# A change to a kernel

A Trainium2 kernel in Tile for eight cores. Each change is traced through the code before it is run; then its result is given, and at the end why.

## The inputs

From the reference program:

~~~python
D_MODEL = 1024
BATCH = 1
SEQ = 2048
DEPTH = 1
D_PLE = 256
GRID_W = 64
D_NA = D_MODEL // 2
NA_HEADS = 8
NA_HEAD_DIM = D_NA // NA_HEADS
NA_WIN_H = 8
NA_WIN_W = 16
NA_QBLOCK_W = 16
NA_KBLOCK_W = 32
NA_BIAS_H = 2 * NA_WIN_H - 1
NA_BIAS_W = 2 * NA_WIN_W - 1
D_ML = D_MODEL - D_NA
ML_HEADS = 4
ML_HEAD_DIM = D_ML // ML_HEADS
ML_CONV = 5
ML_CHUNK = 128
N_GATES = 4 * ML_HEADS
D_IN = 3 * D_NA + 4 * D_ML + N_GATES
D_MIX = D_NA + D_ML
N_GROUPS = 4
EXPERTS_PER_GROUP = 8
N_EXPERTS = N_GROUPS * EXPERTS_PER_GROUP
TOP_K = 2
D_EXPERT = 512
MOE_BLOCK = 128
EPS = 1e-6
NEG_INF = -1e30
kernel_name = 'hybrid_na2d_mlstm_hmoe_encoder'
_drawn_inputs = setup_float32
def setup_float32(seed: int = 0) -> dict:
    key = jax.random.key(0)
    ks = jax.random.split(key, 26)
    f32 = jnp.float32
    def nrm(k, shape, scale):
        return jax.random.normal(k, shape, f32) * scale
    def gain(k, shape):
        return 1.0 + nrm(k, shape, 0.02)
    f_bias = jnp.linspace(3.0, 6.0, ML_HEADS, dtype=f32)
    b_gate = jnp.concatenate([
        nrm(ks[2], (DEPTH, ML_HEADS), 0.1),
        f_bias + nrm(ks[3], (DEPTH, ML_HEADS), 0.1),
        nrm(ks[4], (DEPTH, ML_HEADS), 0.1),
        f_bias + nrm(ks[5], (DEPTH, ML_HEADS), 0.1)], axis=-1)
    return {
        'x': nrm(ks[0], (BATCH, SEQ, D_MODEL), 1.0),
        'p': nrm(ks[1], (DEPTH, BATCH, SEQ, D_PLE), 1.0),
        'w_in': nrm(ks[6], (DEPTH, D_MODEL, D_IN), D_MODEL ** -0.5),
        'b_gate': b_gate,
        'conv_w': nrm(ks[7], (DEPTH, ML_CONV, 2 * D_ML), ML_CONV ** -0.5),
        'conv_b': nrm(ks[8], (DEPTH, 2 * D_ML), 0.02),
        'rpb': nrm(ks[9], (DEPTH, NA_HEADS, NA_BIAS_H, NA_BIAS_W), 0.1),
        'g_na': gain(ks[10], (DEPTH, D_NA)),
        'g_ml': gain(ks[11], (DEPTH, D_ML)),
        'w_out': nrm(ks[12], (DEPTH, D_MIX, D_MODEL), D_MIX ** -0.5),
        'g_mix': gain(ks[13], (DEPTH, D_MODEL)),
        'g_moe': gain(ks[14], (DEPTH, D_MODEL)),
        'w_route_group': nrm(ks[15], (DEPTH, D_MODEL, N_GROUPS), D_MODEL ** -0.5),
        'b_route_group': nrm(ks[16], (DEPTH, N_GROUPS), 0.01),
        'w_route_expert': nrm(ks[17], (DEPTH, D_MODEL, N_EXPERTS), D_MODEL ** -0.5),
        'b_route_expert': nrm(ks[18], (DEPTH, N_EXPERTS), 0.01),
        'w_exp_gate': nrm(ks[19], (DEPTH, N_EXPERTS, D_MODEL, D_EXPERT), D_MODEL ** -0.5),
        'w_exp_up': nrm(ks[20], (DEPTH, N_EXPERTS, D_MODEL, D_EXPERT), D_MODEL ** -0.5),
        'w_exp_down': nrm(ks[21], (DEPTH, N_EXPERTS, D_EXPERT, D_MODEL), D_EXPERT ** -0.5),
        'g_ple': gain(ks[22], (DEPTH, D_MODEL)),
        'w_ple': nrm(ks[23], (DEPTH, D_PLE, D_MODEL), D_PLE ** -0.5),
        'w_ple_gate': nrm(ks[24], (DEPTH, D_MODEL, D_MODEL), D_MODEL ** -0.5),
        'g_final': gain(ks[25], (D_MODEL,)),
    }
def setup_float32(seed=0):
    import zlib
    import numpy as np
    out = dict(_drawn_inputs(seed))
    spreads = {}
    factors = {'conv_b': 5.146,
     'g_na': 8.677,
     'g_ml': 16.028,
     'b_route_group': 29.642,
     'b_route_expert': 15.853,
     'g_ple': 64.0,
     'g_final': 7.855,
     'g_moe': 4.965}
    for name, (base, spread) in spreads.items():
        noise = np.random.default_rng([zlib.crc32(name.encode()), seed]).standard_normal(out[name].shape)
        drawn = base * np.exp(spread * noise) if base else spread * noise
        out[name] = jnp.asarray(drawn.astype(out[name].dtype))
    for name, factor in factors.items():
        out[name] = (out[name] * factor).astype(out[name].dtype)
    return out
def setup_inputs():
    return {k: jnp.asarray(v).astype(jnp.bfloat16) for k, v in setup_float32(0).items()}
~~~

## The kernel

This version passes the check below. Parts that the changes do not touch are left out, as marked.

~~~python
import math
from contextlib import ExitStack
import numpy as np
import ml_dtypes
import concourse.bass as bass
from concourse import mybir
from concourse.masks import make_identity
from concourse.kernels.custom_comms.mesh import tile_mesh_allgather_device, tile_mesh_einops_device, MESH_ALLTOALL_FLAT_PATTERN
dt = mybir.dt
AF = mybir.ActivationFunctionType
OP = mybir.AluOpType
AX = mybir.AxisListType
BF, F16, F32, F32R, I32 = dt.bfloat16, dt.float16, dt.float32, dt.float32r, dt.int32
NPBF = ml_dtypes.bfloat16
GRP = [list(range(8))]
# ... lines 16 to 24 left out
def _np_consts():
# ... lines 26 to 29 left out
    for rt, R in enumerate((0, 8, 24)):
        for ct, j in enumerate((0, 1, 3)):
            kr0 = KR0[R // 8]
            for n in range(16):
                for l in range(32):
                    kr, kc = kr0 + n, KB[j] + l
                    r, cc = R + qr, 16 * j + qc
                    rs = np.clip(r - 4, 0, 24)
                    cs = np.clip(cc - 8, 0, 48)
# ... lines 39 to 48 left out
def kernel(tc, ins, outs, dbg=None):
    nc = tc.nc
    out = outs[0]
    consts = _np_consts()
    pid = nc.partition_id()
    head = pid // 2
# ... lines 55 to 67 stand in the diff
    utab = dram("utab", [23, 64], BF)
    es = ExitStack()
    with es:
        cst = es.enter_context(tc.tile_pool(name="cst", bufs=1))
        ps = es.enter_context(tc.psum_pool(name="ps", bufs=1))
        keep = es.enter_context(tc.tile_pool(name="keep", bufs=1))
        def big(d=F32, n=512):
            return ps.tile([128, n], d, name="pbig", tag="big", bufs=4)
        def ptr(d=BF, n=1024):
            return ps.tile([128, n], d, name="ptr", tag="tr", bufs=2)
        def psm(p, n, d=F32):
# ... lines 79 to 88 stand in the diff
        def load_x(j):
# ... lines 90 to 109 stand in the diff
        V.tensor_copy(idb[:], idf[:])
        idh = cst.tile([128, 128], F16, name="idh")
        V.tensor_copy(idh[:], idf[:])
        onesf = cst.tile([128, 128], F32, name="onesf")
        V.memset(onesf[:], 1.0)
        mhalf = cst.tile([128, 16], F32, name="mhalf")
        V.memset(mhalf[:], -0.5)
        iof = cst.tile([128, 128], F32, name="iof")
        G.iota(iof[:], pattern=[[1, 128]], base=0, channel_multiplier=0, allow_small_or_imprecise_dtypes=True)
        tokid = cst.tile([128, 16], F32, name="tokid")
        G.iota(tokid[:], pattern=[[128, 16]], base=1, channel_multiplier=1, allow_small_or_imprecise_dtypes=True)
        def rsqrt_mean(dst, src, n, cols):
# ... lines 122 to 186 stand in the diff
        for a in range(2):
            for k in range(5):
                G.tensor_scalar(cdg[:, a, k, :], idf[:], cw[:, a, k:k + 1], None, OP.mult)
        zq = Z.tile([128, 2, 2052], F32R, name="zq")
        V.memset(zq[:, :, 0:2].bitcast(F32), 0.0)
        V.memset(zq[:, :, 2050:2052].bitcast(F32), 0.0)
        def conv(blk):
            lo = blk * 512
            for a in range(2):
                pcv = big()
                for k in range(5):
                    T.matmul(pcv[:], cdg[:, a, k, :], zq[:, a, lo + k:lo + k + 512], start=k == 0, stop=k == 4)
                th2 = Z.tile([128, 512], F32, name="th2", tag="th2", bufs=2)
                S.activation(th2[:], pcv[:], AF.Tanh, scale=0.5, bias=cbh[:, a:a + 1])
                G.tensor_scalar(th2[:], th2[:], 1.0, None, OP.add)
                V.scalar_tensor_tensor((qml, kml)[a][:, lo:lo + 512], pcv[:], cw[:, a, 5:6], th2[:], OP.add, OP.mult)
# ... lines 203 to 206 left out
        def na_tables():
            nc.scalar.dma_start(bias[:], nc.inline_tensor(consts["namask"], name="namask").ap().rearrange("p (a n l) -> p a n l", a=9, n=16))
            zt = Z.tile([23, 64], BF, name="zt")
            V.memset(zt[:], 0.0)
            nc.sync.dma_start(utab, zt[:])
            nc.sync.dma_start(utab[4:19, 16:47], ins["rpb"][0][bass.ds(pid, 1)].rearrange("o a b -> (o a) b"))
            Ur = Z.tile([128, 768], BF, name="Ur")
            for qr in range(8):
                src = bass.AP(utab.tensor, utab.offset + qr * 64, [[1, 16], [64, 16], [1, 48]])
                (nc.sync if qr % 2 else nc.scalar).dma_start(Ur[qr * 16:(qr + 1) * 16].rearrange("p (n l) -> p n l", n=16), src)
            Jb = Z.tile([128, 128], BF, name="Jb")
            nc.sync.dma_start(Jb[:], nc.inline_tensor(consts["flip"], name="flip").ap())
            U = Z.tile([128, 16, 48], BF, name="U")
            for hf in range(2):
                pu = big()
                T.matmul(pu[:, 0:384], Jb[:], Ur[:, hf * 384:(hf + 1) * 384], start=True, stop=True)
                V.tensor_copy(U[:, hf * 8:hf * 8 + 8, :], pu[:, 0:384].rearrange("p (n l) -> p n l", n=8))
            for rt in range(3):
                for ct in range(3):
                    r0 = 4 if rt == 0 else 0
                    nr = 12 if rt != 1 else 16
                    c0 = (16, 8, 0)[ct]
                    bt = bias[:, rt * 3 + ct, 0:nr, :]
                    G.tensor_tensor(bt, bt, U[:, r0:r0 + nr, c0:c0 + 32], OP.add)
        def vtiles(blk):
            for g in (2 * blk, 2 * blk + 1):
                pt = psm(128, 256, F16)
                for j in range(4):
                    T.transpose(pt[:, j * 64:(j + 1) * 64], vB[:, g, j, :], idh[0:64, 0:64])
                S.copy(Vt[:, g, :, :], pt[:].rearrange("p (j d) -> p j d", j=4))
        kv = kT[:].rearrange("p (r c) -> p r c", c=64)
        def na_group(R8, j):
            nr, kr0 = NR[R8], KR0[R8]
            n = nr * 32
            rt = (0, 1, 1, 2)[R8]
            ct = (0, 1, 1, 2)[j]
            pS = big()
            T.matmul(pS[:, :n], idb[:], bias[:, rt * 3 + ct, 0:nr, :], start=True, stop=False)
# ... lines 245 to 251 stand in the diff
            V.reciprocal(rc[:], sm[:])
            pt = ptr(F16, 512)
# ... lines 254 to 260 stand in the diff
                T.matmul(po[:], PT[:, t * 128:(t + 1) * 128], Vt[:, kr0 // 4 + t, j, :], start=t == 0, stop=t == nk - 1)
            os_ = NA.tile([128, 64], F32, name="os_", tag="os_", bufs=3)
            S.activation(os_[:], po[:], AF.Copy, scale=rc[:, 0:1])
# ... lines 264 to 271 stand in the diff
                stats(xt[:], ms[:, j:j + 1])
                pt = ptr(BF, 1024)
                for k in range(8):
                    T.transpose(pt[:, k * 128:(k + 1) * 128], xt[:, k * 128:(k + 1) * 128], idb[:])
                dst = aT[:, :, jj * 128:(jj + 1) * 128]
                src = pt[:].rearrange("p (k t) -> p k t", k=8)
                if jj % 2:
                    S.copy(dst, src)
                else:
                    V.tensor_copy(dst, src)
                if j + 4 < 16:
                    load_x(j + 4)
            b4 = slice(blk * 4, blk * 4 + 4)
            rsqrt_mean(rs[:, b4], ms[:, b4], 1024, 4)
            prb = big()
            for jj in range(4):
                j = blk * 4 + jj
# ... lines 289 to 296 stand in the diff
                for k in range(8):
                    T.matmul(pz[:], wA[:, k, m * 128:(m + 1) * 128], aT[:, k, :], start=k == 0, stop=k == 7)
                if m == 0:
                    bl = "p (r j c) -> p j r c"
                    qb = qT[:, t0:t0 + 512].rearrange("p (j r c) -> p j r c", j=4, r=8)
                    for jb in range(4):
                        V.scalar_tensor_tensor(qb[:, jb], pz[0:64, :].rearrange(bl, r=8, j=4)[:, jb], 0.125, rb[0:64, :].rearrange(bl, r=8, j=4)[:, jb], OP.mult, OP.mult)
                    V.tensor_tensor(kT[:, t0:t0 + 512], pz[64:128, :], rb[64:128, :], OP.mult)
                elif m == 3:
                    V.tensor_tensor(vT[:, t0:t0 + 512], pz[:], rb[:], OP.mult)
                    vr = vT[0:64, t0:t0 + 512].rearrange("p (r c) -> p r c", c=64)
                    for jb in range(4):
# ... lines 309 to 355 stand in the diff
            for d in range(2):
                for a, t in enumerate((GI, GF)):
                    for hh in range(1):
# ... lines 359 to 379 stand in the diff
            V.tensor_tensor_scan(bb[F_, :], onesf[F_, :], lf[F_, :], 0.0, OP.mult, OP.add)
            V.tensor_tensor_scan(bb[R_, ::-1], onesf[R_, :], lf[R_, ::-1], 0.0, OP.mult, OP.add)
# ... lines 382 to 388 stand in the diff
            V.tensor_copy(tot[F_, 1:2], pm[F_, 127:128])
            V.tensor_copy(tot[R_, 1:2], pm[R_, 0:1])
# ... lines 391 to 402 stand in the diff
            V.tensor_tensor_scan(mnew[:, 0:16], mr[:, 0:16], gr[:, 0:16], 0.0, OP.max, OP.add)
            V.tensor_tensor_scan(mnew[:, 32:48][:, ::-1], mr[:, 32:48][:, ::-1], gr[:, 32:48][:, ::-1], 0.0, OP.max, OP.add)
            V.tensor_copy(R3[:, 0, 1:16], mnew[:, 0:15])
            V.tensor_copy(R3[:, 0, 32:47], mnew[:, 33:48])
            V.tensor_tensor(R3[:, 1, :], gr, mnew[:], OP.subtract)
# ... lines 408 to 421 stand in the diff
                T.transpose(pcol[:, a * 48:(a + 1) * 48], t[:], idf[0:48, 0:48])
            V.tensor_copy(col[:].rearrange("p a b -> p (a b)"), pcol[:])
            V.tensor_tensor(ww[:, 0, :], col[:, 0, :], bc[:, 1, :], OP.add)
            V.tensor_tensor(ww[:, 1, :], bc[:, 0, :], col[:, 2, :], OP.subtract)
            V.tensor_tensor(ww[:, 2, :], col[:, 1, :], col[:, 2, :], OP.add)
# ... lines 427 to 432 stand in the diff
                pt = psm(128, 256, F16)
                for c in range(4):
                    c16 = g * 4 + c
                    T.transpose(pt[:, c * 64:(c + 1) * 64], vT[64:128, c16 * 128:(c16 + 1) * 128], idh[64:128, 64:128])
                S.copy(Va[:, g * 4:g * 4 + 4, 0:64], pt[:].rearrange("p (j d) -> p j d", j=4))
                pt = ptr(F16, 512)
# ... lines 439 to 462 left out
            B2 = mix.enter_context(tc.tile_pool(name="B2", bufs=1))
            num = B2.tile([128, 2, 16, 65], F32, name="num")
# ... lines 465 to 498 left out
            for j in range(4):
                na_group(3, j)
            a2a(na_rcv.rearrange("a b c -> (a b c)"), na_snd.rearrange("a b c -> (a b c)"))
            for g in range(1, 4):
                ml_group(g)
            dn = B2.tile([128, 2, 16], F32, name="dn")
            S.activation(dn[:], num[:, :, :, 64], AF.Abs)
            V.tensor_tensor(dn[:], dn[:], ww[:, 2, :].rearrange("p (a b) -> p a b", a=3)[:, 0:3:2, :], OP.max)
# ... lines 507 to 515 stand in the diff
        D = dst_.enter_context(tc.tile_pool(name="D", bufs=1))
        def bcast(pool, name, ap, n):
            t = pool.tile([128, n], BF, name=name)
            nc.scalar.dma_start(t[:], ap.partition_broadcast(128))
# ... lines 520 to 543 left out
        for k in range(8):
            if k % 2:
                S.copy(w_out[:, k], w_ob[:, k])
            else:
                G.tensor_copy(w_out[:, k], w_ob[:, k])
# ... lines 549 to 556 stand in the diff
            S.activation(junk[:], src, AF.Square, accum_out=m[:])
            r = C.tile([128, 1], F32, name="rs_" + tag, tag="rs_" + tag, bufs=2)
            rsqrt_mean(r[:], m[:], 1024, 1)
            return r
# ... lines 561 to 567 stand in the diff
            S.activation(sq[:], yn[h][:], AF.Square)
            ss = D.tile([128, 8], F32, name="ss", tag="ss", bufs=2)
            V.tensor_reduce(ss[:], sq[:], axis=AX.X, op=OP.add)
            r8 = D.tile([128, 8], F32, name="r8", tag="r8", bufs=2)
            rsqrt_mean(r8[:], ss[:], 64, 8)
            V.tensor_tensor(yn[h][:], yn[h][:], r8[:].unsqueeze(2).to_broadcast([128, 8, 64]), OP.mult)
            G.tensor_tensor(yn[h][:].rearrange("p a b -> p (a b)"), yn[h][:].rearrange("p a b -> p (a b)"), g_na[:], OP.mult)
# ... lines 575 to 584 left out
        def project(h, src, k0):
            pt = ptr(F32, 512)
# ... lines 587 to 598 left out
        V.tensor_tensor(sig_o[:], sig_o[:], g_ml[:].unsqueeze(1).to_broadcast([128, 2, 512]), OP.mult)
        wrt = D.tile([128, 8, 36], F32, name="wrt")
        V.tensor_tensor(wrt[:], wrs[:], gm8[:].unsqueeze(2).to_broadcast([128, 8, 36]), OP.mult)
        jtab = C.tile([128, 2, 32], F32, name="jtab")
        gtab = C.tile([128, 32], F32, name="gtab")
# ... lines 604 to 609 stand in the diff
            project(h, ym[h], 4)
            for n in range(2):
                V.tensor_tensor(h1[:, h, n * 512:(n + 1) * 512], pz[h][n][:], own[:, h, n * 512:(n + 1) * 512], OP.add)
# ... lines 613 to 619 stand in the diff
                for k in range(4):
                    T.transpose(pt[:, k * 128:(k + 1) * 128], h1[:, h, (q * 4 + k) * 128:(q * 4 + k + 1) * 128], idf[:])
                S.copy(hT[:, q * 4:q * 4 + 4, :].rearrange("p k t -> p (k t)"), pt[:])
            pl = psm(128, 36)
            for k in range(8):
# ... lines 625 to 631 stand in the diff
        def sc(name, n=1):
            return C.tile([128, 2, n], F32, name=name)
        lgg, lge = lg[:, :, 0:4], lg[:, :, 4:36]
        lem = sc("lem", 32)
        gm = sc("gm")
        V.tensor_reduce(gm[:], lgg, axis=AX.X, op=OP.max)
        pen = sc("pen", 4)
        V.tensor_tensor(pen[:], lgg, gm[:].to_broadcast([128, 2, 4]), OP.is_equal)
        V.tensor_scalar(pen[:], pen[:], 1.0, BIG, OP.subtract, OP.mult)
        for h in range(2):
            V.tensor_tensor(lem[:, h].rearrange("p (a b) -> p a b", a=4), lge[:, h].rearrange("p (a b) -> p a b", a=4), pen[:, h].unsqueeze(2).to_broadcast([128, 4, 8]), OP.add)
# ... lines 643 to 659 stand in the diff
        V.tensor_tensor(eg[:], lgg, gm[:].to_broadcast([128, 2, 4]), OP.subtract)
        S.activation(eg[:], eg[:], AF.Exp)
        V.tensor_reduce(sg[:], eg[:], axis=AX.X, op=OP.add)
# ... lines 663 to 665 left out
        S.activation(ee[:], dd[:], AF.Exp)
# ... lines 667 to 678 left out
        C2 = es.enter_context(tc.tile_pool(name="C2", bufs=1))
        pp = C2.tile([128, 2, 1024], BF, name="pp")
        w_pg = C2.tile([128, 8, 1024], BF, name="w_pg")
        Mx = es.enter_context(ExitStack())
        M = Mx.enter_context(tc.tile_pool(name="M", bufs=1))
# ... lines 684 to 694 left out
        for h in range(2):
            pt = ptr(BF, 1024)
            for k in range(2):
                T.transpose(pt[:, k * 128:(k + 1) * 128], pin[:, h, k * 128:(k + 1) * 128], idb[:])
            pT = M.tile([128, 2, 128], BF, name="pT", tag="pT", bufs=2)
            S.copy(pT[:].rearrange("p k t -> p (k t)"), pt[:, 0:256])
            for n in range(2):
                pq = big()
# ... lines 703 to 714 stand in the diff
        pf = psm(128, 128)
        mkf = mk[:].rearrange("p g t -> p (g t)")
        T.matmul(pf[:, 0:64], trib[:], mkf, start=True, stop=True)
        T.matmul(pf[:, 64:128], oneb[:], mkf, start=True, stop=True)
        pft = M.tile([128, 2, 4, 16], F32, name="pft")
# ... lines 720 to 786 left out
        def moe_xt(X):
            XT = M.tile([128, 8, 128], BF, name="XT", tag="XT", bufs=3)
            pt = ptr(BF, 1024)
# ... lines 790 to 793 left out
        def moe_gu(XT, er):
# ... lines 795 to 800 left out
            hid = M.tile([128, 512], BF, name="hid", tag="hid", bufs=2)
            V.tensor_tensor(hid[:], pu_[:], sl[:], OP.mult)
            return hid
        def moe_ht(hid, n):
            pt2 = ptr(BF, 512)
            for k in range(4):
                T.transpose(pt2[:, k * 128:(k + 1) * 128], hid[:, k * 128:(k + 1) * 128], idb[:])
# ... lines 808 to 813 stand in the diff
                T.matmul(pq[:], hT_[:, k, :], Wd[:, bass.ds(er, 1), k, n * 512:(n + 1) * 512].rearrange("p o f -> p (o f)"), start=k == 0, stop=k == 3)
            Y = M.tile([128, 512], BF, name="Y", tag="Y", bufs=3)
            if i % 2:
# ... lines 817 to 823 stand in the diff
        XTs = [moe_xt(Xs[0])]
        hids, hTs = [], []
        for i in range(NT_STATIC):
            if i + 1 < NT_STATIC:
                XTs.append(moe_xt(Xs[i + 1]))
            if i + 3 < NT_STATIC:
                Xs.append(moe_in(ix[:, 0, i + 3:i + 4]))
# ... lines 831 to 849 left out
        Mx.close()
        E = es.enter_context(tc.tile_pool(name="E", bufs=1))
        for n in range(2):
            for h in range(2):
                for a in range(2):
                    Yg = E.tile([128, 512], BF, name="Yg", tag="Yg", bufs=4)
# ... lines 856 to 886 stand in the diff
~~~

## The check

Each version is built for the chip and then run in the instruction-level simulator with its race detector on. The run must end, and the outputs must be finite and agree with the reference within bounds. A version can fail by a data race, a semaphore race, a deadlock, NaN or inf, wrong values, a read of memory that it has not written, or a refusal by the build. The simulator fills memory that was never written with NaN and refuses most reads of bytes that still belong to an earlier tile. Tile gives a tile its slot at its first write; tiles of one tag take their slots in the order in which the code first writes them, while other ready work may be reordered; a deadlock over slots is found when the kernel is built.

## Change 1, to the kernel above

~~~diff
--- before.py
+++ after.py
@@ -55,13 +55,10 @@
     V, S, G, T = nc.vector, nc.scalar, nc.gpsimd, nc.tensor
     def dram(name, shape, d):
         return nc.dram_tensor(name, shape, d).ap()
-    gat_in = dram("gat_in", [16, 256], F32)
     gat_all = dram("gat_all", [8, 16, 256], F32)
     na_snd = dram("na_snd", [8, 256, 64], F32)
     na_rcv = dram("na_rcv", [8, 256, 64], F32)
-    ml_snd = dram("ml_snd", [8, 256, 64], F32)
-    ml_rcv = dram("ml_rcv", [8, 256, 64], F32)
-    t_snd = [dram("t_snd%d" % h, [128, 1024], BF) for h in range(2)]
+    ml_rcv = dram("ml_rcv", [8, 128, 128], F32)
     t_all = dram("t_all", [2, 1024, 1024], BF)
     e_buf = [dram("e_buf%d" % n, [2048, 512], BF) for n in range(2)]
     e_rcv = [dram("e_rcv%d" % n, [2048, 512], BF) for n in range(2)]
@@ -79,10 +76,18 @@
             return ps.tile([p, n], d, name="psm", tag="sm", bufs=2)
         def a2a(dst, src):
             tile_mesh_einops_device(tc, dst, src, rearrange=MESH_ALLTOALL_FLAT_PATTERN, replica_groups=GRP)
+        def share(dst, src, **how):
+            with tc.collective(replica_groups=GRP, shared_outs=[dst], sems=1) as cl:
+                (recv,) = cl.sems
+                n = cl.remote_dma_broadcast_einops(dst, src, remote_sem=recv, **how)
+                cl.wait_inc(recv, n, acquire=[dst])
         x_in, w_in = ins["x"][0], ins["w_in"][0]
         mix = es.enter_context(ExitStack())
         A = mix.enter_context(tc.tile_pool(name="A", bufs=1))
         NA = mix.enter_context(tc.tile_pool(name="NA", bufs=1))
+        GT = mix.enter_context(tc.tile_pool(name="GT", bufs=1))
+        ow = ExitStack()
+        OW = ow.enter_context(tc.tile_pool(name="OW", bufs=1, side="right"))
         zs = mix.enter_context(ExitStack())
         Z = zs.enter_context(tc.tile_pool(name="Z", bufs=1))
         xts = {}
@@ -90,20 +95,29 @@
             xts[j] = Z.tile([128, 1024], BF, name="xt", tag="xt", bufs=4)
             nc.sync.dma_start(xts[j][:], x_in[j * 128:(j + 1) * 128, :])
         load_x(0)
+        load_x(1)
         wr = w_in.rearrange("(k p) e -> p k e", p=128)
-        wst = Z.tile([128, 8, 528], BF, name="wst", tag="wst", bufs=1)
-        gst = cst.tile([128, 8], BF, name="gst")
-        nc.scalar.dma_start(gst[:], ins["g_mix"][0].rearrange("(k p) -> p k", p=128))
+        rows = cst.tile([22, 128], BF, name="rows")
+        nc.scalar.dma_start(rows[0:8], ins["g_mix"][0].rearrange("(k p) -> k p", p=128))
+        wst = OW.tile([128, 8, 512], BF, name="wst")
         for a, (c0, st, n) in enumerate(((0, 64, 64), (512, 64, 64), (1536, 0, 128), (2048, 0, 128), (1024, 64, 64), (2560, 64, 64))):
             o = (0, 64, 128, 256, 384, 448)[a]
             off = pid * 64 + c0 if st else head * 128 + c0
             eng = nc.sync if a % 2 else nc.scalar
             eng.dma_start(wst[:, :, o:o + n], wr[:, :, bass.ds(off, n)])
-        for j in range(1, 4):
+        for j in range(2, 4):
             load_x(j)
+        for a in range(2):
+            cs = slice(8 + 6 * a, 13 + 6 * a)
+            nc.scalar.dma_start(rows[cs], ins["conv_w"][0][:, bass.ds(head * 128 + 512 * a, 128)])
+            nc.scalar.dma_start(rows[13 + 6 * a:14 + 6 * a], ins["conv_b"][0][bass.ds(head * 128 + 512 * a, 128)].rearrange("(o c) -> o c", o=1))
         own = keep.tile([128, 2, 1024], BF, name="own")
         nc.scalar.dma_start(own[:], x_in[bass.ds(pid * 256, 256), :].rearrange("(a p) d -> p a d", p=128))
         sig_o = keep.tile([128, 2, 512], F32, name="sig_o")
+        bg16 = cst.tile([16, 1], BF, name="bg16")
+        nc.scalar.dma_start(bg16[:], ins["b_gate"][0].rearrange("(p o) -> p o", o=1))
+        wO = OW.tile([128, 8, 528], F32R, name="wO")
+        nc.gpsimd.dma_start(wO[:], wr[:, :, 3072:3600])
         idf = cst.tile([128, 128], F32, name="idf")
         make_identity(nc, idf[:])
         idb = cst.tile([128, 128], BF, name="idb")
@@ -122,65 +136,59 @@
             t = cst.tile([128, 16], F32, name="rsq_t", tag="rsq_t", bufs=4)
             V.tensor_scalar(t[:, :cols], src, 1.0 / n, EPS, OP.mult, OP.add)
             G.tensor_tensor(dst, t[:, :cols], mhalf[:, :cols], OP.pow)
-        gmix = cst.tile([128, 8], F32, name="gmix")
-        V.tensor_copy(gmix[:], gst[:])
+        cols = cst.tile([128, 22], F32, name="cols")
+        prw = psm(128, 22, BF)
+        T.transpose(prw[:], rows[:], idb[0:22, 0:22])
+        V.tensor_copy(cols[:], prw[:])
+        gmix = cols[:, 0:8]
+        cw = cols[:, 8:20].rearrange("p (a k) -> p a k", a=2)
+        gmb = OW.tile([128, 1024], BF, name="gmb")
+        nc.scalar.dma_start(gmb[:], ins["g_mix"][0].partition_broadcast(128))
         wA = Z.tile([128, 8, 512], F32R, name="wA")
         for k in range(8):
-            S.activation(wA[:, k, :], wst[:, k, 0:512], AF.Copy, scale=gmix[:, k:k + 1])
+            if k % 2:
+                V.tensor_scalar(wA[:, k, :], wst[:, k, :], gmix[:, k:k + 1], None, OP.mult)
+            else:
+                S.activation(wA[:, k, :], wst[:, k, :], AF.Copy, scale=gmix[:, k:k + 1])
         qT = A.tile([64, 2048], F32R, name="qT")
         kT = A.tile([64, 2048], F32R, name="kT")
         vT = A.tile([128, 2048], F16, name="vT")
         vB = Z.tile([64, 8, 4, 128], F16, name="vB")
         qml = A.tile([128, 2048], F16, name="qml")
         kml = A.tile([128, 2048], F16, name="kml")
-        wO = Z.tile([128, 8, 528], F32R, name="wO")
-        bg16 = cst.tile([16, 1], BF, name="bg16")
-        nc.scalar.dma_start(bg16[:], ins["b_gate"][0].rearrange("(p o) -> p o", o=1))
         bg = cst.tile([16, 1], F32, name="bg")
         V.tensor_copy(bg[:], bg16[:])
         def stats(xt, ms):
             junk = Z.tile([128, 1024], BF, name="junk", tag="junk", bufs=1)
             S.activation(junk[:], xt, AF.Square, accum_out=ms)
-        def own_prep():
-            wov = Z.tile([128, 8, 528], BF, name="wov", tag="wst", bufs=1)
-            nc.scalar.dma_start(wov[:], wr[:, :, 3072:3600])
-            for k in range(8):
-                G.tensor_scalar(wO[:, k, :], wov[:, k, :], gmix[:, k:k + 1], None, OP.mult)
         def own_phase():
-            oms = Z.tile([128, 2], F32, name="oms")
-            ors = Z.tile([128, 2], F32, name="ors")
+            oms = OW.tile([128, 2], F32, name="oms")
+            ors = OW.tile([128, 2], F32, name="ors")
             for h in range(2):
                 stats(own[:, h, :], oms[:, h:h + 1])
             rsqrt_mean(ors[:], oms[:], 1024, 2)
-            ownT = Z.tile([128, 8, 256], F32R, name="ownT")
+            ownT = OW.tile([128, 8, 256], F32R, name="ownT")
             for h in range(2):
-                xs = Z.tile([128, 1024], F32, name="xs", tag="xs", bufs=1)
-                V.tensor_scalar(xs[:], own[:, h, :], ors[:, h:h + 1], None, OP.mult)
                 for q in range(2):
+                    xs = OW.tile([128, 512], F32, name="xs", tag="xs", bufs=1)
+                    V.scalar_tensor_tensor(xs[:], own[:, h, q * 512:(q + 1) * 512], ors[:, h:h + 1], gmb[:, q * 512:(q + 1) * 512], OP.mult, OP.mult)
                     pt = ptr(F32, 512)
                     for k in range(4):
-                        T.transpose(pt[:, k * 128:(k + 1) * 128], xs[:, (q * 4 + k) * 128:(q * 4 + k + 1) * 128], idf[:])
+                        T.transpose(pt[:, k * 128:(k + 1) * 128], xs[:, k * 128:(k + 1) * 128], idf[:])
                     V.tensor_copy(ownT[:, q * 4:q * 4 + 4, h * 128:(h + 1) * 128], pt[:].rearrange("p (k t) -> p k t", k=4))
             pg = psm(16, 256)
             for k in range(8):
                 T.matmul(pg[:], wO[:, k, 512:528], ownT[:, k, :], start=k == 0, stop=k == 7)
-            gsb = Z.tile([16, 256], F32, name="gsb")
+            gsb = OW.tile([16, 256], F32, name="gsb")
             V.tensor_scalar(gsb[:], pg[:], bg[:, 0:1], None, OP.add)
-            nc.sync.dma_start(gat_in, gsb[:])
-            tile_mesh_allgather_device(tc, gat_all, gat_in, replica_groups=GRP)
+            share(gat_all, gsb[:], repeat="R p f -> S R p f")
             for h in range(2):
                 po = big()
                 for k in range(8):
                     T.matmul(po[:], ownT[:, k, h * 128:(h + 1) * 128], wO[:, k, 0:512], start=k == 0, stop=k == 7)
-                th = Z.tile([128, 512], F32, name="th", tag="th2", bufs=2)
+                th = OW.tile([128, 512], F32, name="th", tag="th", bufs=1)
                 S.activation(th[:], po[:], AF.Tanh, scale=0.5)
                 V.tensor_scalar(sig_o[:, h, :], th[:], 0.5, 0.5, OP.mult, OP.add)
-        cw16 = Z.tile([128, 2, 6], BF, name="cw16")
-        for a in range(2):
-            nc.scalar.dma_start(cw16[:, a, 0:5], ins["conv_w"][0][:, bass.ds(head * 128 + 512 * a, 128)].rearrange("k c -> c k"))
-            nc.scalar.dma_start(cw16[:, a, 5:6], ins["conv_b"][0][bass.ds(head * 128 + 512 * a, 128)].rearrange("(c o) -> c o", o=1))
-        cw = Z.tile([128, 2, 6], F32, name="cw")
-        V.tensor_copy(cw[:], cw16[:])
         cbh = Z.tile([128, 2], F32, name="cbh")
         V.tensor_scalar(cbh[:], cw[:, :, 5], 0.5, None, OP.mult)
         cdg = Z.tile([128, 2, 5, 128], F32R, name="cdg")
@@ -245,7 +253,7 @@
             T.matmul(pS[:, :n], qT[:, (R8 * 4 + j) * 128:(R8 * 4 + j + 1) * 128], kv[:, kr0:kr0 + nr, KB[j]:KB[j] + 32], start=False, stop=True)
             nm = NA.tile([128, 1], F32, name="nm", tag="nm", bufs=4)
             V.tensor_reduce(nm[:], pS[:, :n], axis=AX.X, op=OP.max, negate=True)
-            P = NA.tile([128, 512], F16, name="P", tag="P", bufs=3)
+            P = NA.tile([128, 512], F16, name="P", tag="P", bufs=2)
             sm = NA.tile([128, 1], F32, name="sm", tag="smr", bufs=4)
             S.activation(P[:, :n], pS[:, :n], AF.Exp, bias=nm[:, 0:1], accum_out=sm[:, 0:1])
             rc = NA.tile([128, 1], F32, name="rc", tag="rcr", bufs=4)
@@ -254,7 +262,7 @@
             nk = n // 128
             for t in range(nk):
                 T.transpose(pt[:, t * 128:(t + 1) * 128], P[:, t * 128:(t + 1) * 128], idh[:])
-            PT = NA.tile([128, 512], F16, name="PT", tag="PT", bufs=3)
+            PT = NA.tile([128, 512], F16, name="PT", tag="PT", bufs=2)
             V.tensor_copy(PT[:, :n], pt[:, :n])
             po = psm(128, 64)
             for t in range(nk):
@@ -264,8 +272,9 @@
             for hf in range(2):
                 dst = na_snd[R8 * 2 + hf].rearrange("(r c) f -> r c f", c=64)[:, j * 16:j * 16 + 16, :]
                 (nc.sync if hf and R8 < 2 else nc.scalar).dma_start(dst, os_[hf * 64:hf * 64 + 64, :])
-        def zblk(blk):
-            aT = Z.tile([128, 8, 512], F32R, name="aT", tag="aT", bufs=2)
+        aTs, rbs = {}, {}
+        def zprep(blk):
+            aT = aTs[blk] = Z.tile([128, 8, 512], F32R, name="aT", tag="aT", bufs=2)
             for jj in range(4):
                 j = blk * 4 + jj
                 xt = xts[j]
@@ -289,8 +298,10 @@
                 dg = Z.tile([128, 128], F32, name="dg", tag="dg", bufs=2)
                 V.tensor_scalar(dg[:], idf[:], rs[:, j:j + 1], None, OP.mult)
                 T.matmul(prb[:, jj * 128:(jj + 1) * 128], onesf[:], dg[:], start=True, stop=True)
-            rb = Z.tile([128, 512], F32, name="rb", tag="rb", bufs=2)
+            rb = rbs[blk] = Z.tile([128, 512], F32, name="rb", tag="rb", bufs=2)
             S.copy(rb[:], prb[:])
+        def zmm(blk):
+            aT, rb = aTs[blk], rbs[blk]
             t0 = blk * 512
             for m in range(4):
                 pz = big()
@@ -309,47 +320,13 @@
                         G.tensor_copy(vB[:, blk * 2:blk * 2 + 2, jb, :].rearrange("p g (r c) -> p g r c", c=32), vr.rearrange("p (g r) c -> p g r c", r=4)[:, :, :, KB[jb]:KB[jb] + 32])
                 else:
                     V.tensor_tensor(zq[:, m - 1, 2 + t0:2 + t0 + 512], pz[:], rb[:], OP.mult)
-        zblk(0)
-        own_prep()
-        na_tables()
-        zblk(1)
-        own_phase()
-        vtiles(0)
-        vtiles(1)
-        for j in range(4):
-            na_group(0, j)
-        conv(0)
-        zblk(2)
-        vtiles(2)
-        for j in range(4):
-            na_group(1, j)
-        conv(1)
-        zblk(3)
-        vtiles(3)
-        conv(2)
-        conv(3)
-        zs.close()
-        P1 = es.enter_context(tc.tile_pool(name="P1", bufs=1, side="right"))
-        Wg = P1.tile([128, 4, 8, 512], BF, name="Wg")
-        Wu = P1.tile([128, 4, 8, 512], BF, name="Wu")
-        Wd = P1.tile([128, 4, 4, 1024], BF, name="Wd")
-        def load_expert(g):
-            for t, n in ((Wg, "w_exp_gate"), (Wu, "w_exp_up"), (Wd, "w_exp_down")):
-                nc.sync.dma_start(t[:, g], ins[n][0][bass.ds(pid + 8 * g, 1)].rearrange("o (k p) f -> p (o k) f", p=128))
-        B = mix.enter_context(tc.tile_pool(name="B", bufs=1))
-        if True:
-            mlm = B.tile([128, 1024], BF, name="mlm")
-            col = B.tile([128, 3, 48], F32, name="col")
-            ww = B.tile([128, 4, 48], F32, name="ww")
-            mub = B.tile([48, 128], BF, name="mub")
-            Va = B.tile([128, 16, 65], F16, name="Va")
-            Cp = B.tile([128, 2, 17, 65], F16, name="Cp")
-            us = ExitStack()
-            U_ = us.enter_context(tc.tile_pool(name="U_", bufs=1))
-            zz = U_.tile([128, 512], BF, name="zz")
-            V.memset(zz[:], 0.0)
-            GI = U_.tile([48, 128], F32, name="GI")
-            GF = U_.tile([48, 128], F32, name="GF")
+        mlm = GT.tile([128, 1024], BF, name="mlm")
+        col = GT.tile([128, 3, 48], F32, name="col")
+        ww = GT.tile([128, 4, 48], F32, name="ww")
+        mub = GT.tile([48, 128], BF, name="mub")
+        def ml_gates():
+            GI = GT.tile([48, 128], F32, name="GI")
+            GF = GT.tile([48, 128], F32, name="GF")
             V.memset(GI[:], 0.0)
             V.memset(GF[:], 0.0)
             gv = gat_all.rearrange("r g (h l) -> r g h l", h=2)
@@ -359,21 +336,15 @@
                         src = gv[:, bass.ds(head + (2 * d + a) * 4, 1), :, :].rearrange("r o h l -> (r o) h l")
                         nc.sync.dma_start(t[32 * d:32 * d + 16, :], src)
             nc.scalar.dma_start(mlm[:], nc.inline_tensor(consts["mlmask"], name="mlmask").ap())
-            for g in range(2):
-                load_expert(g)
-            for n in range(2):
-                nc.sync.dma_start(e_buf[n].rearrange("(a p) f -> p a f", p=128), zz[:].unsqueeze(1).to_broadcast([128, 16, 512]))
-            for g in range(2, 4):
-                load_expert(g)
-            e1 = U_.tile([48, 128], F32, name="e1")
+            e1 = GT.tile([48, 128], F32, name="e1")
             S.activation(e1[:], GF[:], AF.Abs)
             S.activation(e1[:], e1[:], AF.Exp, scale=-1.0)
             S.activation(e1[:], e1[:], AF.Ln, bias=1.0)
-            lf = U_.tile([48, 128], F32, name="lf")
+            lf = GT.tile([48, 128], F32, name="lf")
             V.scalar_tensor_tensor(lf[:], GF[:], 0.0, e1[:], OP.min, OP.subtract)
-            bb = U_.tile([48, 128], F32, name="bb")
-            cc = U_.tile([48, 128], F32, name="cc")
-            pm = U_.tile([48, 128], F32, name="pm")
+            bb = GT.tile([48, 128], F32, name="bb")
+            cc = GT.tile([48, 128], F32, name="cc")
+            pm = GT.tile([48, 128], F32, name="pm")
             V.memset(bb[:], 0.0)
             V.memset(pm[:], 0.0)
             F_, R_ = slice(0, 16), slice(32, 48)
@@ -382,7 +353,7 @@
             V.tensor_tensor(cc[:], GI[:], bb[:], OP.subtract)
             V.tensor_tensor_scan(pm[F_, :], cc[F_, :], cc[F_, :], -3e38, OP.max, OP.max)
             V.tensor_tensor_scan(pm[R_, ::-1], cc[R_, ::-1], cc[R_, ::-1], -3e38, OP.max, OP.max)
-            tot = U_.tile([48, 2], F32, name="tot")
+            tot = GT.tile([48, 2], F32, name="tot")
             V.memset(tot[:], 0.0)
             V.tensor_copy(tot[F_, 0:1], bb[F_, 127:128])
             V.tensor_copy(tot[R_, 0:1], bb[R_, 0:1])
@@ -391,12 +362,12 @@
             prow = psm(1, 96)
             T.matmul(prow[:, 0:48], tot[:, 0:1], idf[0:48, 0:48], start=True, stop=True)
             T.matmul(prow[:, 48:96], tot[:, 1:2], idf[0:48, 0:48], start=True, stop=True)
-            row = U_.tile([1, 96], F32, name="row")
+            row = GT.tile([1, 96], F32, name="row")
             V.tensor_copy(row[:], prow[:])
             gr, mr = row[:, 0:48], row[:, 48:96]
-            mrow = U_.tile([1, 49], F32, name="mrow")
-            mnew = U_.tile([1, 48], F32, name="mnew")
-            R3 = U_.tile([1, 3, 48], F32, name="R3")
+            mrow = GT.tile([1, 49], F32, name="mrow")
+            mnew = GT.tile([1, 48], F32, name="mnew")
+            R3 = GT.tile([1, 3, 48], F32, name="R3")
             V.memset(mrow[:], 0.0)
             V.memset(mnew[:], 0.0)
             V.memset(R3[:], 0.0)
@@ -408,14 +379,14 @@
             V.tensor_tensor(R3[:, 2, :], R3[:, 1, :], R3[:, 0, :], OP.add)
             pbc = psm(128, 144)
             T.matmul(pbc[:], onesf[0:1, :], R3[:].rearrange("p a b -> p (a b)"), start=True, stop=True)
-            bc = U_.tile([128, 3, 48], F32, name="bc")
+            bc = GT.tile([128, 3, 48], F32, name="bc")
             V.tensor_copy(bc[:].rearrange("p a b -> p (a b)"), pbc[:])
             pmc = psm(48, 1)
             T.matmul(pmc[:], R3[:, 0, :], onesf[0:1, 0:1], start=True, stop=True)
-            mcol = U_.tile([48, 1], F32, name="mcol")
+            mcol = GT.tile([48, 1], F32, name="mcol")
             V.tensor_copy(mcol[:], pmc[:])
             V.tensor_scalar(mub[:], pm[:], mcol[:, 0:1], None, OP.max)
-            muf = U_.tile([48, 128], F32, name="muf")
+            muf = GT.tile([48, 128], F32, name="muf")
             V.tensor_copy(muf[:], mub[:])
             pcol = psm(128, 144)
             for a, t in enumerate((cc, bb, muf)):
@@ -427,6 +398,52 @@
             V.tensor_scalar(ww[:, 2, :], ww[:, 2, :], -1.0, math.log(4.0 * math.sqrt(128.0)), OP.mult, OP.add)
             V.tensor_copy(ww[:, 3, :], bc[:, 2, :])
             S.activation(ww[:].rearrange("p a b -> p (a b)"), ww[:].rearrange("p a b -> p (a b)"), AF.Exp)
+        zz = cst.tile([128, 512], BF, name="zz")
+        G.memset(zz[:], 0.0)
+        def load_w(t, n):
+            for g in range(4):
+                nc.sync.dma_start(t[:, g], ins[n][0][bass.ds(pid + 8 * g, 1)].rearrange("o (k p) f -> p (o k) f", p=128))
+        zprep(0)
+        zprep(1)
+        zmm(0)
+        own_phase()
+        ow.close()
+        P1 = es.enter_context(tc.tile_pool(name="P1", bufs=1, side="right"))
+        Wg = P1.tile([128, 4, 8, 512], BF, name="Wg")
+        na_tables()
+        zprep(2)
+        zmm(1)
+        load_w(Wg, "w_exp_gate")
+        ml_gates()
+        vtiles(0)
+        vtiles(1)
+        for j in range(4):
+            na_group(0, j)
+        conv(0)
+        zprep(3)
+        zmm(2)
+        for n in range(2):
+            nc.sync.dma_start(e_buf[n].rearrange("(a p) f -> p a f", p=128), zz[:].unsqueeze(1).to_broadcast([128, 16, 512]))
+        vtiles(2)
+        for j in range(4):
+            na_group(1, j)
+        conv(1)
+        zmm(3)
+        vtiles(3)
+        conv(2)
+        conv(3)
+        zs.close()
+        P2 = es.enter_context(tc.tile_pool(name="P2", bufs=1, side="right"))
+        Wu = P2.tile([128, 4, 8, 512], BF, name="Wu")
+        Wd = P2.tile([128, 4, 4, 1024], BF, name="Wd")
+        load_w(Wu, "w_exp_up")
+        load_w(Wd, "w_exp_down")
+        B = mix.enter_context(tc.tile_pool(name="B", bufs=1))
+        if True:
+            Va = B.tile([128, 16, 65], F16, name="Va")
+            Cp = B.tile([128, 2, 17, 65], F16, name="Cp")
+            us = ExitStack()
+            U_ = us.enter_context(tc.tile_pool(name="U_", bufs=1))
             V.memset(Va[:, :, 64:65], 1.0)
             kt = U_.tile([128, 16, 128], F16, name="kt")
             for g in range(4):
@@ -507,9 +524,9 @@
             V.reciprocal(dn[:], dn[:])
             for d in range(2):
                 (V, G)[d].tensor_tensor(num[:, d, :, 0:64], num[:, d, :, 0:64], dn[:, d].unsqueeze(2).to_broadcast([128, 16, 64]), OP.mult)
-            V.tensor_tensor(num[:, 0, :, 0:64], num[:, 0, :, 0:64], num[:, 1, :, 0:64], OP.add)
-            nc.scalar.dma_start(ml_snd.rearrange("r (h p) f -> p (r h) f", p=128), num[:, 0, :, 0:64])
-            a2a(ml_rcv.rearrange("a b c -> (a b c)"), ml_snd.rearrange("a b c -> (a b c)"))
+            hm = B2.tile([128, 8, 128], F32, name="hm")
+            V.tensor_tensor(hm[:].rearrange("p r (h f) -> p (r h) f", h=2), num[:, 0, :, 0:64], num[:, 1, :, 0:64], OP.add)
+            share(ml_rcv, hm[:], rearrange="R p S f -> S R p f")
         mix.close()
         C = es.enter_context(tc.tile_pool(name="C", bufs=1))
         dst_ = es.enter_context(ExitStack())
@@ -549,8 +566,6 @@
         h1 = C.tile([128, 2, 1024], F32, name="h1")
         w12 = C.tile([128, 2, 2], F32, name="w12")
         gix = C.tile([128, 2, 2], I32, name="gix")
-        code_snd = dram("code_snd", [8, 2, 128], F32)
-        code_rcv = dram("code_rcv", [8, 2, 128], F32)
         def token_ms(src, tag):
             m = C.tile([128, 1], F32, name="ms_" + tag, tag="ms_" + tag, bufs=2)
             junk = C.tile([128, 1024], BF, name="junkc", tag="junkc", bufs=1)
@@ -561,7 +576,7 @@
         ym, pz, yT = [], [], []
         for h in range(2):
             t = D.tile([128, 8, 64], F32, name="ym", tag="ym", bufs=2)
-            nc.scalar.dma_start(t[:], ml_rcv[:, h * 128:(h + 1) * 128, :].rearrange("r p f -> p r f"))
+            nc.scalar.dma_start(t[:], ml_rcv[:, :, h * 64:(h + 1) * 64].rearrange("r p f -> p r f"))
             ym.append(t)
         def norm_na(h):
             sq = D.tile([128, 8, 64], F32, name="sq", tag="sq", bufs=2)
@@ -604,6 +619,7 @@
         for h in range(2):
             G.iota(jtab[:, h], pattern=[[0, 4], [256, 8]], base=h * 128, channel_multiplier=1, allow_small_or_imprecise_dtypes=True)
         G.iota(gtab[:], pattern=[[1, 4], [0, 8]], base=1, channel_multiplier=0, allow_small_or_imprecise_dtypes=True)
+        tbs_ = []
         lg = C.tile([128, 2, 36], F32, name="lg")
         for h in range(2):
             norm_ml(h)
@@ -613,7 +629,7 @@
             r1 = token_ms(h1[:, h, :], "h1")
             tb_ = D.tile([128, 1024], BF, name="tb_", tag="tb_", bufs=2)
             V.scalar_tensor_tensor(tb_[:], h1[:, h, :], r1[:, 0:1], g_moe[:], OP.mult, OP.mult)
-            nc.sync.dma_start(t_snd[h], tb_[:])
+            tbs_.append(tb_)
             hT = D.tile([128, 8, 128], F32, name="hT", tag="hT", bufs=2)
             for q in range(2):
                 pt = ptr(F32, 512)
@@ -625,7 +641,7 @@
                 T.matmul(pl[:], hT[:, k, :], wrt[:, k, :], start=k == 0, stop=k == 7)
             V.scalar_tensor_tensor(lg[:, h, :], pl[:], r1[:, 0:1], brt[:], OP.mult, OP.add)
             if h == 0:
-                tile_mesh_allgather_device(tc, t_all[0], t_snd[0], replica_groups=GRP)
+                share(t_all[0].rearrange("(r p) f -> r p f", r=8), tb_[:], repeat="R p f -> S R p f")
         if dbg == "h1":
             nc.sync.dma_start(out.rearrange("(h p) f -> p h f", p=128), h1[:])
             return
@@ -643,17 +659,13 @@
         t8 = sc("t8", 8)
         sel = sc("sel", 32)
         cd = sc("cd", 8)
-        cT = C.tile([8, 2, 128], F32, name="cT")
-        pc = psm(8, 256)
+        cda = C.tile([128, 8, 16], F32, name="cda")
         for h in range(2):
             V.max(t8[:, h], lem[:, h])
             V.scalar_tensor_tensor(sel[:, h], lem[:, h], t8[:, h, 1:2], gtab[:], OP.is_ge, OP.mult)
             V.tensor_reduce(cd[:, h], sel[:, h].rearrange("p (g c) -> p c g", g=4), axis=AX.X, op=OP.add)
-            T.transpose(pc[:, h * 128:(h + 1) * 128], cd[:, h], idf[:])
-        V.tensor_copy(cT[:].rearrange("p a b -> p (a b)"), pc[:])
-        nc.sync.dma_start(code_snd, cT[:])
-        a2a(code_rcv.rearrange("a b c -> (a b c)"), code_snd.rearrange("a b c -> (a b c)"))
-        tile_mesh_allgather_device(tc, t_all[1], t_snd[1], replica_groups=GRP)
+        share(cda[:], cd[:].rearrange("p h c -> p (h c)"), repeat="R p f -> S p R f")
+        share(t_all[1].rearrange("(r p) f -> r p f", r=8), tbs_[1][:], repeat="R p f -> S R p f")
         eg = sc("eg", 4)
         sg = sc("sg")
         dd = sc("dd")
@@ -703,12 +715,8 @@
                 for k in range(2):
                     T.matmul(pq[:], pT[:, k, :], w_pl[:, k, n * 512:(n + 1) * 512], start=k == 0, stop=k == 1)
                 S.copy(pp[:, h, n * 512:(n + 1) * 512], pq[:])
-        ctr = M.tile([16, 128], F32, name="ctr")
-        nc.sync.dma_start(ctr[:], code_rcv.rearrange("r h p -> (r h) p"))
-        pcd = psm(128, 16)
-        T.transpose(pcd[:], ctr[:], idf[0:16, 0:16])
         code = M.tile([128, 16], F32, name="code")
-        V.tensor_copy(code[:], pcd[:])
+        V.tensor_copy(code[:].unsqueeze(2), cda[:].rearrange("p r (h c) -> p (r h) c", c=8)[:, :, bass.ds(pid, 1)])
         mk = M.tile([128, 4, 16], BF, name="mk")
         for g in range(4):
             V.tensor_scalar(mk[:, g, :], code[:], float(g + 1), None, OP.is_equal)
@@ -808,6 +816,7 @@
             hT_ = M.tile([128, 4, 128], BF, name="hT_", tag="hT%d" % n)
             S.copy(hT_[:].rearrange("p k t -> p (k t)"), pt2[:, 0:512])
             return hT_
+        scat = [[], []]
         def moe_down(hT_, er, n, si, i):
             pq = big()
             for k in range(4):
@@ -817,7 +826,10 @@
                 S.copy(Y[:], pq[:])
             else:
                 V.tensor_copy(Y[:], pq[:])
-            G.indirect_dma_start(out=e_buf[n], out_offset=bass.IndirectOffsetOnAxis(ap=si, axis=0), in_=Y[:], in_offset=None, bounds_check=2047, oob_is_err=False)
+            w = G.indirect_dma_start(out=e_buf[n], out_offset=bass.IndirectOffsetOnAxis(ap=si, axis=0), in_=Y[:], in_offset=None, bounds_check=2047, oob_is_err=False)
+            for o in scat[n]:
+                tc.declare_no_dep(w.ins, o.ins, reason="slots hold distinct tokens")
+            scat[n].append(w)
         def er_of(ap):
             return T.value_load(ap, min_val=0, max_val=3)
         Xs = [moe_in(ix[:, 0, i:i + 1]) for i in range(3)]
@@ -856,31 +868,31 @@
                     G.indirect_dma_start(out=Yg[:], out_offset=None, in_=e_rcv[n], in_offset=bass.IndirectOffsetOnAxis(ap=gix[:, h, a:a + 1], axis=0))
                     hn = h1[:, h, n * 512:(n + 1) * 512]
                     V.scalar_tensor_tensor(hn, Yg[:], w12[:, h, a:a + 1], hn, OP.mult, OP.add)
+        rTs = []
         for h in range(2):
             h2 = h1[:, h, :]
             r2 = token_ms(h2, "h2")
-            rb_ = E.tile([128, 1024], BF, name="rb_", tag="rb_", bufs=1)
+            rb_ = E.tile([128, 1024], BF, name="rb_", tag="rb_", bufs=2)
             V.scalar_tensor_tensor(rb_[:], h2, r2[:, 0:1], g_ple[:], OP.mult, OP.mult)
-            rT = E.tile([128, 8, 128], BF, name="rT", tag="rT", bufs=1)
+            rT = E.tile([128, 8, 128], BF, name="rT", tag="rT", bufs=2)
             pt = ptr(BF, 1024)
             for k in range(8):
                 T.transpose(pt[:, k * 128:(k + 1) * 128], rb_[:, k * 128:(k + 1) * 128], idb[:])
             S.copy(rT[:].rearrange("p k t -> p (k t)"), pt[:])
+            rTs.append(rT)
+        for h in range(2):
+            h2 = h1[:, h, :]
             for n in range(2):
                 pq = big()
                 for k in range(8):
-                    T.matmul(pq[:], rT[:, k, :], w_pg[:, k, n * 512:(n + 1) * 512], start=k == 0, stop=k == 7)
+                    T.matmul(pq[:], rTs[h][:, k, :], w_pg[:, k, n * 512:(n + 1) * 512], start=k == 0, stop=k == 7)
                 sgm = E.tile([128, 512], F32, name="sgm", tag="sgm", bufs=2)
                 S.activation(sgm[:], pq[:], AF.Tanh, scale=0.5)
-                G.tensor_scalar(sgm[:], sgm[:], 0.5, 0.5, OP.mult, OP.add)
-                V.tensor_tensor(sgm[:], sgm[:], pp[:, h, n * 512:(n + 1) * 512], OP.mult)
-                V.tensor_tensor(h2[:, n * 512:(n + 1) * 512], h2[:, n * 512:(n + 1) * 512], sgm[:], OP.add)
+                V.scalar_tensor_tensor(sgm[:], sgm[:], 1.0, pp[:, h, n * 512:(n + 1) * 512], OP.add, OP.mult)
+                V.scalar_tensor_tensor(h2[:, n * 512:(n + 1) * 512], sgm[:], 0.5, h2[:, n * 512:(n + 1) * 512], OP.mult, OP.add)
             r3 = token_ms(h2, "h3")
             ob = E.tile([128, 1024], BF, name="ob", tag="ob", bufs=2)
             V.scalar_tensor_tensor(ob[:], h2, r3[:, 0:1], g_fin[:], OP.mult, OP.mult)
             every = E.tile([128, 8, 1024], BF, name="every%d" % h)
-            with tc.collective(replica_groups=GRP, shared_outs=[every[:]], sems=1) as cl:
-                (recv,) = cl.sems
-                cl.remote_dma_broadcast_einops(every[:], ob[:], remote_sem=recv, repeat="R p f -> S p R f")
-                cl.wait_inc(recv, 16, acquire=[every[:]])
+            share(every[:], ob[:], repeat="R p f -> S p R f")
             nc.sync.dma_start(out[0].rearrange("(r h p) f -> p h r f", h=2, p=128)[:, h], every[:])
~~~

### Trace

1. Hunks in order.
 - DRAM: `gat_in`, `ml_snd`, `t_snd` go; `ml_rcv` becomes [8,128,128].
 - `share` is added; pools `GT` (left) and `OW` (right) are added.
 - `rows` [22,128] replaces `gst` and `cw16`. `wst` moves to `OW` at 512 columns, and `wO` comes by a casting DMA.
 - `cols`, `prw` (PSUM tag `sm`), `gmix` and `cw` are derived from `rows`; `gmb` is added.
 - `own_phase` uses `gmb` and half-width `xs`.
 - `P` and `PT` drop to 2 buffers.
 - `zblk` splits into `zprep` and `zmm`; `ml_gates` moves earlier; weight loads are regrouped into `P1` and `P2`.
 - `hm` is shared into `ml_rcv`; `tb_` and `cda` are shared directly.
 - The scatters get `declare_no_dep`; the tail is split into two loops.

2. `share`: `n = cl.remote_dma_broadcast_einops(...)` and then `cl.wait_inc(recv, n, acquire=[dst])`. The passing code waited for 16 on the same call shape. Whether the returned value is the expected increment is not printed, and the Trainium skill does not say. Each call has its own `sems=1`, so two shares do not name one semaphore in the source. Nothing printed gives a fault here.

3. `rows`: which of its 22 partitions are written?
 - `rows[0:8]` receives `g_mix` as (8,128), so partitions 0 to 7.
 - a=0: `cs = slice(8, 13)` receives `conv_w`, five rows, so 8 to 12. `rows[13:14]` receives `conv_b`.
 - a=1: `cs = slice(14, 19)`, so 14 to 18. `rows[19:20]` receives `conv_b`.
 The sum is 8 + 2·(5+1) = 20 partitions, 0 to 19. No printed line writes partitions 20 and 21, and no memset of `rows` appears. The tile is made in this hunk, and its next mention is the transpose.

4. Who reads them? `T.transpose(prw[:], rows[:], idb[0:22, 0:22])` takes all 22 partitions, with a 22-row identity. The read therefore covers 2·128 bf16 elements that were never written. `cst` is opened first and no earlier pool's bytes lie there; the simulator fills such bytes with NaN.

5. Could the excess be harmless because `gmix` is `cols[:, 0:8]` and `cw` is `cols[:, 8:20]`? Columns 20 and 21 of `cols` have no reader. However, the transpose instruction itself reads the bytes, and `V.tensor_copy(cols[:], prw[:])` reads the resulting columns 20 and 21. The tensor engine page of the Trainium skill (TensorE: Matmul & The Clock Gate) describes a transpose as a matmul against the identity, `out = in.T @ identity`. Read as arithmetic, output column j sums over 22 partitions, and NaN times the identity's 0 is NaN, so every column would be NaN. Read as pure movement, only columns 20 and 21 are. In both readings the unwritten operand is read, on every schedule.

6. Operand legality of the same transpose: input BF, output `psm(128, 22, BF)`, same dtype. The count of 22 is even, so the paired half-word writes in PSUM stay aligned. 44 bytes fit one bank. The build has no evident reason to refuse it before the run.

7. `cw` layout: columns 8 to 12 are taps for a=0, 13 its bias, 14 to 18 and 19 for a=1. The view `"p (a k) -> p a k"` gives k=5 as the bias, matching `cw[:, a, 5:6]` and `cw[:, :, 5]`. The used indices are right.

8. `wO`: source bf16, destination F32R, a cast, issued from `nc.gpsimd`, which the DMA page (DMA: Bandwidth & Descriptors) requires for casts. The gain moved to the other operand: `xs = own * ors * gmb`, with `gmb` indexed by the same `q * 512` slice. The product is unchanged. In the transpose, k of 0..3 indexes the 512-wide `xs`. This is consistent.

9. Order of `zprep`/`zmm` against two `aT` slots: zprep(0) and zprep(1) take slots 0 and 1, then zmm(0) reads slot 0. zprep(2) is traced after that, so it gets slot 0. zmm(1) precedes zprep(3), which gets slot 1, and zmm(2), zmm(3) follow. `rb` goes the same way. `xt`: `load_x(j+4)` sits after the transposes of tile j, four slots, so no cycle arises.

10. Consumers after `zmm`: na_group(0,·) follows zmm(1), and its 12 key rows end at token 768, inside 1024. conv(0) reads `zq` up to column 515, written by zmm(1). na_group(1,·) and conv(1): conv(1) reads to 1027, and zmm(2) precedes it. conv(2) and conv(3) follow zmm(3). These hold.

11. `ml_gates` is called after `own_phase`, whose `share(gat_all, gsb[:], ...)` acquires `gat_all`. The gate DMAs read `gat_all` afterwards. `OW` closes after its last traced reader, and `P1` on the right side reuses the space through releases. Total space cannot be formed, since `Z` and `NA` parts are left out.

12. `ml_rcv`: `hm` is p, r, (h f). "R p S f -> S R p f" gives destination S the block [R, p, 128], and the reader takes `ml_rcv[:, :, h*64:(h+1)*64]` as p r f. The token 256·S + 128·h + p matches the old layout.

13. `cda`: [128, 8, 16] holds R and (h c). The reader forms (r h), c and takes column `pid`, 16 values, the same index order as the old `(r h)` transpose. `t_all[0]` seen as (r p) f receives each rank's 128 rows. `tb_` has bufs=2, so `tbs_[1]` is alive.

14. Scatters: `sel` keeps experts of one group by the `pen` mask, and the top two lie on different cores, since core = expert mod 8. A token therefore reaches a core's `e_buf` at most once, so valid rows are distinct. The slot building is in left-out lines. The zero fill of `e_buf` is still ordered, because only scatter pairs are exempted.

15. Tail: `rb_` and `rT` have two buffers for h=0,1. The algebra 0.5·(tanh+1)·pp + h2 equals the old form.

16. Weighing: the only fault found is step 4. It is certain on every schedule and sits near the kernel's start, before any collective or scatter. Its symptom could be named as NaN on the way, but its nature is a read of two partitions of `rows` that nothing wrote. The forecast is a failure by a read of never-written memory, with NaN as the next most likely label.

Verdict before the run: it reads memory that it has not written, or goes out of bounds (chance of passing: 12 in 100).

### Result

The version produced NaN or inf.

~~~text
concourse.bass_interp.WorkerFailure: Worker process crashed during simulation: 1 (exit code 1), 2 (exit code 1), 3 (exit code 1), 4 (exit code 1), 5 (exit code 1), 6 (exit code 1), 7 (exit code 1), 8 (exit code 1)
Worker 1 raised bass_rust.NonfiniteError: psm_171 has 256 nan elements, 9.090909090909092%
(The other workers' errors are in this exception's `raised`, and on stderr.)
~~~

## Trying a fix

Step 4 of the trace found it. `psm_171` is `prw`, 22 columns on 128 partitions, 2816 elements; its 256 nan elements, 9.0909 %, are two columns, fed by unwritten partitions 20 and 21 of `rows`. The 22s must become 20, the count written and used.

~~~diff
--- before.py
+++ after.py
@@ -98,5 +98,5 @@
         load_x(1)
         wr = w_in.rearrange("(k p) e -> p k e", p=128)
-        rows = cst.tile([22, 128], BF, name="rows")
+        rows = cst.tile([20, 128], BF, name="rows")
         nc.scalar.dma_start(rows[0:8], ins["g_mix"][0].rearrange("(k p) -> k p", p=128))
         wst = OW.tile([128, 8, 512], BF, name="wst")
@@ -137,7 +137,7 @@
             V.tensor_scalar(t[:, :cols], src, 1.0 / n, EPS, OP.mult, OP.add)
             G.tensor_tensor(dst, t[:, :cols], mhalf[:, :cols], OP.pow)
-        cols = cst.tile([128, 22], F32, name="cols")
-        prw = psm(128, 22, BF)
-        T.transpose(prw[:], rows[:], idb[0:22, 0:22])
+        cols = cst.tile([128, 20], F32, name="cols")
+        prw = psm(128, 20, BF)
+        T.transpose(prw[:], rows[:], idb[0:20, 0:20])
         V.tensor_copy(cols[:], prw[:])
         gmix = cols[:, 0:8]
~~~

Partitions 0 to 19 of `rows` are all written, so the 20-row transpose reads only loaded bytes, and `gmix` and `cw` still cover columns 0 to 19. The count stays even and no tile grows, so space is safe. The first failure stopped near the start, so the shares, the scatters with `declare_no_dep` and the regrouped weight loads may hide a second fault. The traced indices agree, so a pass is more likely than not. Chance of passing: 74 in 100.

The patched version passed the check.

The patched version passes, so sizes of 20 cure the fault for the check. Nothing of the change is given up and no order is added. The cause's "The 22s must become 20" is too strong: `rows` could keep 22 partitions if a memset cleared it before its DMAs. The pass also shows that no second fault for this check lay behind the first. The patched version was not run on a chip.

## Why change 1 failed

The rules that decide the case are the stated one that unwritten memory is filled with NaN and a check that stops the run at an intermediate PSUM tile whose NaN columns are read, here `prw`, which `V.tensor_copy(cols[:], prw[:])` reads whole, whether or not a later slice of `cols` reads those columns. Before the change `gst` and `cw16` were filled whole by their DMAs and never transposed, so no surplus existed.

On a chip. Only the checker objects to this; by the code and the pages no harm to the result on a chip follows (not run).

The trace in hindsight. The verdict was right that the version fails, and steps 3 and 4 decided it and hold. The checker reported the fault by its symptom, so the label that step 16 and the verdict put first, a read of unwritten memory, was not the one reported; NaN, which step 16 named as the next most likely, was.

Step 5 left two readings open. The result settles it for the simulator: its transpose moves values and does not spread NaN across the columns. Step 6's view that the build would accept the transpose is settled too, since the run started.

Step 2 on the returned `n` and step 14 on slot building rested on unprinted parts, and step 10's key rows used left-out tables. The patched version keeps all three and passes the check.

To carry over. When several small loads are packed into one tile that is then transposed whole, add up the partitions that DMAs or a memset write, each counted once, and compare the sum with the tile's first dimension and the identity's size, even if no later slice uses the surplus columns.
